# A change to a kernel

A Trainium2 kernel in raw Bass. Each change is traced through the code before it is run; then its result is given, and at the end why.

## The inputs

From the reference program:

~~~python
D_MODEL = 1024
BATCH = 1
SEQ = 256
DEPTH = 2
CTX_LEN = 256
GRID_W = 64
MLA_HEADS = 8
QK_NOPE_DIM = 64
QK_ROPE_DIM = 32
QK_HEAD_DIM = QK_NOPE_DIM + QK_ROPE_DIM
V_HEAD_DIM = 64
Q_LORA_RANK = 256
KV_LORA_RANK = 128
MLA_OUT = MLA_HEADS * V_HEAD_DIM
CONV_DIM = 512
CONV_K = 3
IN_SPLITS = [Q_LORA_RANK,
             Q_LORA_RANK + KV_LORA_RANK,
             Q_LORA_RANK + KV_LORA_RANK + QK_ROPE_DIM,
             Q_LORA_RANK + KV_LORA_RANK + QK_ROPE_DIM + CONV_DIM,
             Q_LORA_RANK + KV_LORA_RANK + QK_ROPE_DIM + 2 * CONV_DIM]
D_IN = Q_LORA_RANK + KV_LORA_RANK + QK_ROPE_DIM + 3 * CONV_DIM
KV_COL_START = Q_LORA_RANK
KV_COL_END = Q_LORA_RANK + KV_LORA_RANK + QK_ROPE_DIM
MIX_WIDTH = MLA_OUT + CONV_DIM
D_FF = 2816
N_MOD = 9
ROPE_BASE = 10000.0
EPS = 1e-6
Q_BLOCK = 128
ATTN_SCALE = 1.0 / math.sqrt(QK_HEAD_DIM)
DEPTH_2 = 1
D_MIX = D_MODEL
ML_HEADS = 4
ML_HEAD_DIM = 128
ML_WIDTH = ML_HEADS * ML_HEAD_DIM
HG_HEADS = 4
CONV_W = 3
def setup_inputs(seed=0):
    out = dict(first_inputs(seed))
    for name, value in second_inputs(seed + 1).items():
        if name != "x":
            out[name + "_2"] = value
    return out
def setup_inputs(seed=0):
    import zlib
    import numpy as np
    out = dict(_drawn_inputs(seed))
    spreads = {}
    factors = {'ctx': 3.245,
     'b_ada': 3.037,
     'q_norm_w': 8.0,
     'kv_norm_w': 8.0,
     'norm1_w_2': 2.976,
     'mlstm_norm_w_2': 14.704,
     'hgrn_lb_logits_2': 8.0,
     'hgrn_norm_w_2': 3.113,
     'norm2_w_2': 6.541}
    for name, (base, spread) in spreads.items():
        noise = np.random.default_rng([zlib.crc32(name.encode()), seed]).standard_normal(out[name].shape)
        drawn = base * np.exp(spread * noise) if base else spread * noise
        out[name] = __import__('jax').numpy.asarray(drawn.astype(out[name].dtype))
    for name, factor in factors.items():
        out[name] = (out[name] * factor).astype(out[name].dtype)
    return out
~~~

## The kernel

This version passes the check below. Parts that the changes do not touch are left out, as marked.

~~~python
from contextlib import ExitStack
import numpy as np
import concourse.bass as bass
from concourse import mybir
F32 = mybir.dt.float32
F32R = mybir.dt.float32r
U32 = mybir.dt.uint32
ACT = mybir.ActivationFunctionType
ALU = mybir.AluOpType
AX_X = mybir.AxisListType.X
P = 128
D = 1024
KC = D // P
CTX, LAT = 256, 256
T = CTX + LAT
# ... lines 16 to 19 left out
HEADS, NOPE, ROPE, VD = 8, 64, 32, 64
# ... lines 21 to 23 left out
GRID = 64
ROWS = LAT // GRID
EPS = 1e-6
SCALE = QK ** -0.5
UNIT = 2 * P
RING = 3
COLUMN_RING = 2
PAIRS = 3
N_SCALED = 3
MH = 4
# ... lines 34 to 48 left out
LEVELS = 7
# ... lines 50 to 54 left out
GROUPS = (KC, KC, FC - 2 * KC)
# ... lines 56 to 61 left out
BATCH_AT = {unit: (b, pos) for b, units in enumerate(BATCHES) for pos, unit in enumerate(units)}
# ... lines 63 to 103 left out
ORDER = _order()
# ... lines 105 to 121 left out
def build_program(nc, stream, columns_in, cond_in, x_in, ctx2_in, params_in, consts_in, out, until=None):
    with ExitStack() as stack:
# ... lines 124 to 140 left out
        scratch = sb("scratch", [P, N_SCALED + 1, T])
# ... lines 142 to 152 left out
        arena = sb("arena", [P, 2 * FC, T])
        bank = [stack.enter_context(nc.psum_tensor(f"bank{b}", [P, 512], F32)) for b in range(8)]
        sems = {}
        def sem(name):
            if name not in sems:
                sems[name] = stack.enter_context(nc.semaphore(name))
            return sems[name]
# ... lines 160 to 186 left out
        PAIR_BANKS = ((0, 1), (2, 3), (6, 7))
        ROW_BANK, TURN_BANK = 4, 5
        TURNED_BANK = (6, 7, 0, 1)
# ... lines 190 to 240 left out
        class Chain:
            def __init__(self, engine, name):
                self.engine, self.sem, self.n = engine, sem(name), 0
            def mark(self, instruction):
                self.n += 1
                instruction.then_inc(self.sem, 1)
                return self.n
            def wait(self, n):
                self.engine.wait_ge(self.sem, n)
            def link(self, instruction):
                self.wait(self.mark(instruction))
# ... lines 252 to 265 left out
        q_ml = arena[:, 6:8, :].rearrange("p a (b t) -> p (a b) t", b=2)
        k_ml, v_hg = arena[:, 8:12, :], arena[:, 16:20, :]
# ... lines 268 to 272 left out
        q_hg = arena[:, 24:26, :].rearrange("p a (b t) -> p (a b) t", b=2)
        k_hg = [arena[:, 26:30, :], arena[:, 30:34, :]]
        decay = [arena[:, 34:38, :], arena[:, 12:16, :]]
        hg_scores = arena[:, 0:4, :].rearrange("p h (c t) -> p h c t", c=2)
        hg_ctx_scores = arena[:, 4:6, :]
        hg_rows = arena[:, 24:26, :].rearrange("p a (b c v) -> p (a b) c v", b=2, c=2)
        hg_out = arena[:, 16:18, :].rearrange("p a (b t) -> p (a b) t", b=2)
        hg_sums = small[:, 56:64]
# ... lines 281 to 287 stand in the diff
        ml_out = arena[:, 14:16, :].rearrange("p a (b t) -> p (a b) t", b=2)
        ml_sums = small[:, 76:84]
        ml_rec = small[:, 64:68].rearrange("p (d b) -> p d b", d=2)
        ml_den = small[:, 68:72].rearrange("p (d b) -> p d b", d=2)
        ml_floor = small[:, 40:56].rearrange("p (d b h) -> p d b h", d=2, b=2)
        junk = [squares[:, n // 4, n % 4 * P:(n % 4 + 1) * P] for n in range(2 * MH)]
        gate_tmp = [arena[:, 2 + j, :] for j in range(3)]
        u_rows = [scaled[0:MH, 0, :], squares[0:MH, 2, :]]
        m_rows = [x[0:MH, 0, 0:CTX], x[0:MH, 1, 0:CTX]]
        floor_rows = [x[0:MH, 2, 0:CTX], x[0:MH, 3, 0:CTX]]
# ... lines 298 to 307 stand in the diff
        product_b = [arena[:, 12 + e, 0:LAT] for e in range(3)]
        def later(n):
            return not (isinstance(n, int) and n == 0)
        def spread(j, rows):
            return const("ident", j, 1, rows=rows).broadcast_to([rows, P])
        def lat_valid(direction, c):
            if direction == 0:
                return c * P, LAT
# ... lines 316 to 365 left out
        def _(pe):
            class At:
                half, turned, norms, delayed, biased = 0, 0, 0, 0, 0
            def side_sum(at, begins=True):
# ... lines 370 to 377 left out
                for kc in range(KC):
                    g = 32 * (kc % 4)
                    last = nc.tensor.matmul(bank[ROW_BANK][g:g + 32, 0:UNIT], cond[:, kc, strip], raw[at % RING][:, kc, :],
                                            start=pos == 0 and kc < 4, stop=pos == len(BATCHES[b]) - 1 and kc >= 4,
                                            skip_group_check=True)
# ... lines 383 to 397 left out
            def split_product(acc, half, operand, chunks, first_chunk=0, begins_unit=False, start=True, stop=True):
                pe.wait_ge(half_high, half + 1)
# ... lines 400 to 409 left out
                pe.wait_ge(half_ready, half + 1)
# ... lines 411 to 415 left out
            def joint_product(accs, operands, await_chunk, units=1):
                last = [None, None]
                for step in range(KC + 2):
                    for sub, kc in ((0, step), (1, step - 2)):
                        if not 0 <= kc < KC:
                            continue
                        if kc == 0:
                            pe.wait_ge(half_ready, At.half + sub + 1)
# ... lines 424 to 456 left out
            def raw_unit(name, unit, accs, start, marks, at):
# ... lines 458 to 492 left out
                if unit == 0:
# ... lines 494 to 496 left out
                    for u in range(RAW_UNITS):
                        full_wait(pe, at + u if ORDER[at + 1] not in BATCH_AT else at + 2 * u)
                        source = raw[(at + u if ORDER[at + 1] not in BATCH_AT else at + 2 * u) % RING]
# ... lines 500 to 581 left out
            def mla_and_conv(i):
# ... lines 583 to 658 left out
                for n in range(len(units) + 3):
                    if n < len(units):
                        hd, tc, keys = units[n]
# ... lines 662 to 665 left out
                        nc.tensor.matmul(bank[SCORE_BANKS[n % 3]][:, 0:keys], q_heads[0:QK, hd, tc * P:(tc + 1) * P],
                                         k_heads[0:QK, hd, 0:keys], start=True, stop=True).then_inc(sem(f"score{tag}"), 1)
                    m = n - 2
                    if 0 <= m < len(units):
                        keys = units[m][2]
# ... lines 671 to 678 left out
                    if 0 <= m < len(units) and m % 2:
                        r, keys = m // 2, units[m][2]
# ... lines 681 to 694 left out
            def projections():
# ... lines 696 to 699 left out
                gate, first = joint_product([bank[6][:, :], bank[0][:, 0:LAT]], [normed(0), normed(CTX)], await_chunk, 2)
                gate.then_inc(sem("gate_sum"), 1)
                first.then_inc(sem("projection_sum"), 1)
                def turn(n):
                    m = V_HALVES.index(n)
                    pe.wait_ge(sem("projected"), n + 1)
                    if m >= 1:
                        pe.wait_ge(sem("value_moved"), m)
# ... lines 708 to 710 left out
                for n, (name, c) in enumerate(HALVES_B):
# ... lines 712 to 715 left out
                    if n >= 4:
                        pe.wait_ge(sem("projected"), n - 3)
                    start = 0 if name in WIDE else CTX
                    split_product(bank[n % 4][:, 0:T - start], At.half, normed(start), KC, 0, n % 2 == 0)\
                        .then_inc(sem("projection_sum"), 1)
# ... lines 721 to 751 stand in the diff
                            w = hg_ctx_scores[:, hd % 2, c * LAT + b * P:c * LAT + (b + 1) * P] if c < 2 else \
                                hg_scores[:, hd, c - 2, b * P:(b + 1) * P]
                            last = nc.tensor.matmul(bank[4 + hd][:, b * P:(b + 1) * P], w, v_hg[:, c, hd * P:(hd + 1) * P], start=c == 0,
                                                    stop=c == 3, skip_group_check=True)
# ... lines 756 to 761 stand in the diff
                pe.wait_ge(sem("hg_ctx_moved"), MH)
                for d in range(2):
                    for c in range(4):
                        at = MH * (4 * d + c)
                        last = nc.tensor.matmul(bank[2][:, at:at + MH], u_rows[d][:, c * P:(c + 1) * P], const("ident", 0, MH, rows=MH),
                                                start=True, stop=True)
                    for b in range(2):
                        at = 2 * 4 * MH + MH * (2 * d + b)
                        last = nc.tensor.matmul(bank[2][:, at:at + MH], floor_rows[d][:, b * P:(b + 1) * P], const("ident", 0, MH, rows=MH),
# ... lines 771 to 777 stand in the diff
                        pe.wait_ge(sem("ml_decayed"), n - 1)
                    nc.tensor.matmul(bank[2 + d][:, 0:LAT], spread(hd, MH), m_rows[d], start=True, stop=True)\
                        .then_inc(sem("ml_max"), 1)
                def scores(hd):
                    if hd:
                        pe.wait_ge(sem("ml_weighted"), 2 * hd)
                    for c in range(4):
                        last = nc.tensor.matmul(bank[c // 2][:, c % 2 * LAT:(c % 2 + 1) * LAT], k_ml[:, hd, c * P:(c + 1) * P],
                                                q_ml[:, hd, :], start=c % 2 == 0, stop=c % 2 == 1, skip_group_check=True)
# ... lines 787 to 817 left out
            def conv_ffn():
                def pair(p):
# ... lines 820 to 831 left out
                pe.sem_inc(sem("up_moved"), 3)
# ... lines 833 to 837 left out
            pe.sem_inc(sem("pair_moved"), 3)
# ... lines 839 to 859 left out
        def _(act):
            own = Chain(act, "scalar_own")
            class At:
                half = 0
            def convert(at, sub, chunks=KC):
                buffer = At.half % 2
                full_wait(act, at)
                if At.half:
                    act.wait_ge(half_begun, At.half)
# ... lines 869 to 871 left out
            def side(b):
# ... lines 873 to 875 left out
                nc.scalar.activation(side_row[:, :], bank[ROW_BANK][:, 0:UNIT], ACT.Copy).then_inc(sem("side_row"), 1)
            def cond_silu(b):
                act.wait_ge(loaded, 48 + 16 * (b + 1))
                nc.scalar.activation(late[:, 0:2 * D], late[:, 0:2 * D], ACT.Silu).then_inc(sem("cond_rows"), 1)
# ... lines 880 to 886 left out
            def raw_high(name, kc):
                if kc == 0:
                    act.wait_ge(sem("scales_ready"), DELAYED.index(name) + 1)
# ... lines 890 to 894 left out
            def delayed_norm(name, first, second, third):
# ... lines 896 to 903 left out
                nc.scalar.activation(norm_rms[:, 0:(T - t0) // P], sum_bank(name)[:, 0:(T - t0) // P], ACT.Sqrt, bias=const("eps"),
                                     scale=1.0 / D).then_inc(sem("rms_ready"), 1)
# ... lines 906 to 911 left out
                nc.scalar.activation(norm_scale[:, t0:], sum_bank(name)[:, 0:T - t0], ACT.Copy).then_inc(sem("scale_moved"), 1)
# ... lines 913 to 936 left out
            def norm(name, squared=0, then=None):
# ... lines 938 to 942 left out
                nc.scalar.activation(norm_rms[:, 0:(T - t0) // P], bank[SUM_BANK][:, 0:(T - t0) // P], ACT.Sqrt, bias=const("eps"),
                                     scale=1.0 / D).then_inc(sem("rms_ready"), 1)
# ... lines 945 to 958 left out
            def swiglu(name, norm_name, norm_after):
                f, t0 = FFNS.index(name), START[norm_name]
                def silu(p, j):
# ... lines 962 to 1021 left out
            def mla_and_conv(i):
                tag, t0 = f"mix{i}", CTX if i == DEPTH - 1 else 0
                delayed_norm(f"norm2{i}", *(AT[f"in{i}", j] for j in range(3)))
                for n in range(16):
# ... lines 1026 to 1037 left out
                    if n == 9:
                        for j, width in ((0, QR), (1, KVR)):
                            first = t0 if j == 0 else 0
                            act.wait_ge(sem(f"latent_norm_sum{tag}"), j + 1)
                            nc.scalar.activation(latent_rms[:, j, first:], bank[j][:, 0:T - first], ACT.Sqrt, bias=const("eps"),
                                                 scale=1.0 / width).then_inc(sem(f"latent_rms{tag}"), 1)
                for n in list(range(0, 16, 2)) + list(range(16, 20)):
# ... lines 1045 to 1049 left out
                    else:
                        nc.scalar.activation(values[:, n - 16, :], acc[:, :], ACT.Copy).then_inc(sem(f"query_moved{tag}"), 1)
# ... lines 1052 to 1056 left out
                for n in range(len(units) + 2):
                    if n in CONV_STEPS[i]:
                        c = CONV_STEPS[i].index(n)
                        act.wait_ge(sem(f"conv_gated{tag}"), c + 1)
                        nc.scalar.activation(h_hi[:, 4 + c, t0:], squares[:, c, t0:], ACT.Copy).then_inc(sem(f"conv_high{tag}"), 1)
                    if n < len(units):
                        keys = units[n][2]
# ... lines 1064 to 1066 left out
                        nc.scalar.activation(probs[:, n % 3, 0:keys], bank[SCORE_BANKS[n % 3]][:, 0:keys], ACT.Exp,
                                             bias=small[:, n % 4:n % 4 + 1], scale=SCALE,
                                             accum_out=small[:, 8 + n % 4:9 + n % 4]).then_inc(sem(f"exp{tag}"), 1)
                    m = n - 2
                    if m >= 0:
                        keys = units[m][2]
# ... lines 1073 to 1078 left out
            def gate_rows():
                act.wait_ge(sem("gate_abs"), 1)
                own.link(nc.scalar.activation(gate_tmp[0], gate_tmp[0], ACT.Exp, scale=-1.0))
                nc.scalar.activation(gate_tmp[0], gate_tmp[0], ACT.Ln, bias=const("ones", 0, 1)).then_inc(sem("gate_log"), 1)
            def move(n):
# ... lines 1084 to 1105 left out
                last.then_inc(sem("projected"), 1)
            def projections():
                act.wait_ge(sem("bound_logits"), 1)
                for k in range(2):
                    own.link(nc.scalar.activation(bounds[:, k, :, :], small[:, 56:64].rearrange("p (d c) -> p d c", d=2), ACT.Sigmoid,
                                                  scale=-1.0 if k else 1.0))
                nc.scalar.activation(small[:, 33:34], bounds[:, 0, 0, 0:1], ACT.Copy).then_inc(sem("bounds"), 1)
                for n in range(len(HALVES_B) + 2):
                    if n + 1 < len(HALVES_B):
                        convert(AT["in", (n + 1) // 2], (n + 1) % 2)
                    if 1 <= n <= len(HALVES_B):
                        move(n - 1)
                    if n - 2 in V_HALVES:
                        m = V_HALVES.index(n - 2)
                        act.wait_ge(sem("value_turned"), m + 1)
# ... lines 1121 to 1156 stand in the diff
                    if hd >= 2:
                        convert(AT["out", 0], hd - 2)
                nc.scalar.activation(small[:, 72:73], const("eps"), ACT.Sqrt)
                for hd in range(MH):
                    act.wait_ge(sem("hg_out_sum"), hd + 1)
                    for b in range(2):
                        own.mark(nc.scalar.activation(junk[2 * hd + b], bank[4 + hd][:, b * P:(b + 1) * P], ACT.Square,
                                                      accum_out=hg_sums[:, 2 * hd + b:2 * hd + b + 1]))
                own.wait(own.n)
                nc.scalar.activation(hg_sums, hg_sums, ACT.Sqrt, bias=const("eps"), scale=1.0 / P).then_inc(sem("hg_rms"), 1)
            def mlstm():
                act.wait_ge(sem("u_cols"), 1)
                nc.scalar.activation(small[:, 40:56], small[:, 40:56], ACT.Exp).then_inc(sem("ml_floor"), 1)
                for n in range(2 * MH):
# ... lines 1171 to 1181 left out
                    own.wait(own.n)
# ... lines 1183 to 1189 left out
                own.wait(own.n)
                nc.scalar.activation(ml_sums, ml_sums, ACT.Sqrt, bias=const("eps"), scale=1.0 / P).then_inc(sem("ml_rms"), 1)
# ... lines 1192 to 1198 left out
            def num_out(n):
                hd, d = n // 2, n % 2
                if d == 0:
# ... lines 1202 to 1206 left out
                    own.wait(own.n)
# ... lines 1208 to 1213 left out
            def high(part, hd):
                act.wait_ge(sem(f"{part}_gated"), hd + 1)
                source, chunk = (hg_out, hd) if part == "hg" else (ml_out, MH + hd)
                nc.scalar.activation(h_hi[:, chunk, CTX:], source[:, hd, :], ACT.Copy).then_inc(sem("out_high"), 1)
            def conv_ffn():
                def move(p, j, first=False):
# ... lines 1220 to 1222 left out
                    for part in range(2):
                        source = bank[PAIR_BANKS[j][part]][:, 0:LAT]
# ... lines 1225 to 1228 left out
                def gate(p, j):
                    act.wait_ge(sem("tap"), p * N_TAPS + N_TAPS)
                    nc.scalar.activation(acc_b[j][0], acc_b[j][0], ACT.Silu).then_inc(sem("gate_b"), 1)
                def high(p, j):
                    act.wait_ge(sem("product_b"), p + 4)
                    nc.scalar.activation(hidden_hi[:, p, CTX:], product_b[j], ACT.Copy).then_inc(sem("hidden_high"), 1)
# ... lines 1235 to 1273 left out
        def _(dve):
            own = Chain(dve, "vector_own")
            class At:
                half, batches, columns = 0, 0, 0
            def convert(at, sub, chunks=KC):
                buffer = At.half % 2
                dve.wait_ge(half_high, At.half + 1)
                nc.vector.tensor_tensor(w_lo[:, buffer, 0:chunks, :], raw[at % RING][:, 0:chunks, sub * P:(sub + 1) * P],
                                        w_hi[:, buffer, 0:chunks, :].bitcast(F32), ALU.subtract).then_inc(half_ready, 1)
                At.half += 1
            def side(b):
# ... lines 1285 to 1288 left out
                bias = param("b_ada0", 2 * j, 2 * n).rearrange("p (n q) -> p n q", q=2).unsqueeze(3).broadcast_to([P, n, 2, 2])
                nc.vector.tensor_tensor(mods[0][:, 2 * j:2 * (j + n), :].rearrange("p (n q) c -> p n q c", q=2),
                                        turned, bias, ALU.add).then_inc(sem("side_done"), 1)
# ... lines 1292 to 1297 left out
            def column(n):
# ... lines 1299 to 1301 left out
                bias = param("b_mod" if name == "mod" else f"b_{name}", j, 1)
# ... lines 1303 to 1528 left out
            def mla_and_conv(i):
                tag, t0 = f"mix{i}", CTX if i == DEPTH - 1 else 0
                def delayed_latents(u=0):
                    dve.wait_ge(sem(f"latent_sum{tag}"), 2 * u + 2)
                    for sub in range(2):
                        c, first = 2 * u + sub, t0 if u == 0 else 0
                        target = latent[:, c, :] if c < 3 else q_heads[:, HEADS, :]
                        own.link(nc.vector.tensor_tensor(target[:, first:], bank[c][:, 0:T - first], norm_scale[:, first:], ALU.mult))
                        dve.wait_ge(sem("bias_moved"), DELAYED.index(f"norm2{i}") + 1)
# ... lines 1538 to 1540 left out
                        own.wait(own.n)
# ... lines 1542 to 1550 left out
                def rope(r):
# ... lines 1552 to 1560 left out
                    nc.vector.tensor_tensor(f, f, turned, ALU.add).then_inc(sem(f"roped{tag}"), 1)
# ... lines 1562 to 1589 left out
                for n in range(len(units) + 3):
                    if n < len(units):
                        keys = units[n][2]
# ... lines 1593 to 1598 left out
                    if 0 <= m < len(units):
                        keys = units[m][2]
# ... lines 1601 to 1605 left out
                    if 0 <= m < len(units) and m % 2:
                        hd, tc, _ = units[m]
                        dve.wait_ge(sem(f"attend_sum{tag}"), m // 2 + 1)
                        out_ = bank[m // 2 % 2][:, 0:P]
                        high = h_hi[:, hd // 2, tc * P:(tc + 1) * P]
                        own.link(nc.vector.tensor_copy(high, out_))
                        nc.vector.tensor_tensor(h_lo[:, hd // 2, tc * P:(tc + 1) * P], out_, high.bitcast(F32),
                                                ALU.subtract).then_inc(sem(f"attended{tag}"), 1)
# ... lines 1614 to 1618 left out
            def bounds_of_decay():
                logits = param("lb").rearrange("p (d l c) -> p d l c", d=2, l=2)
                nc.vector.tensor_tensor(small[:, 56:64].rearrange("p (d c) -> p d c", d=2), logits[:, :, 0, :], logits[:, :, 1, :],
                                        ALU.subtract).then_inc(sem("bound_logits"), 1)
# ... lines 1623 to 1625 left out
            def gate_rows(part):
# ... lines 1627 to 1630 left out
                if part == 0:
                    dve.wait_ge(sem("qk_conv"), 8)
# ... lines 1633 to 1653 left out
                else:
                    own.mark(nc.vector.tensor_copy(segments(u_rows[1], False), segments(u_back, True)))
                    for a, rows in ((maxima, m_rows), (sums, floor_rows)):
                        own.mark(nc.vector.tensor_copy(rows[0], a[0][:, CTX:]))
                        own.mark(nc.vector.tensor_copy(rows[1], a[1][:, CTX:][:, ::-1]))
                    own.wait(own.n)
                    nc.vector.memset(small[:, 39:40], 0.0).then_inc(sem("gate_rows"), 1)
            def qk_conv(group, c):
                dve.wait_ge(sem("projected"), 4 * group + c + 1)
                windows = [(q_raw[:, c, :], q_ml[:, c, :], ROWS, GRID)] if group == 0 else \
                    [(k_raw[:, c, CTX:], k_ml[:, c, CTX:], ROWS, GRID), (k_raw[:, c, 0:CTX], k_ml[:, c, 0:CTX], 1, CTX)]
                for source, target, rows, cols in windows:
                    source, target = (a.rearrange("p (r c) -> p r c", c=cols) for a in (source, target))
                    own.link(nc.vector.tensor_scalar(target, source, param("qk_conv", KC * 4 + 4 * group + c, 1), None, ALU.mult))
                    for tap, (ro, co), (ri, ci) in taps(rows, cols):
                        to = target[:, ro, co]
# ... lines 1670 to 1684 stand in the diff
                own.link(nc.vector.tensor_scalar(squares[:, 3, :], bank[6][:, :], param("gate_b"), None, ALU.add))
                for n in range(len(HALVES_B) - 1):
                    convert(AT["in", (n + 1) // 2], (n + 1) % 2)
                    if 8 <= n < 16:
                        qk_conv((n - 8) // 4, n % 4)
# ... lines 1690 to 1748 stand in the diff
                            level = LEVELS if stage == "diagonal" else stage
                            mask = const("level", level * P, P).bitcast(U32).unsqueeze(1).broadcast_to([P, MH, P])
                            last = nc.vector.copy_predicated(hg_scores[:, :, c, c * P:(c + 1) * P], mask, scores)
                        if c == 0:
# ... lines 1753 to 1771 stand in the diff
                dve.wait_ge(sem("u_turned"), 1)
                own.link(nc.vector.tensor_copy(small[:, 40:56], bank[2][:, 2 * 4 * MH:3 * 4 * MH]))
                nc.vector.tensor_copy(u_cols, bank[2][:, 0:2 * 4 * MH]).then_inc(sem("u_cols"), 1)
                dve.wait_ge(sem("u_cols"), 1)
                def mask(n):
                    hd, d = n // 2, n % 2
                    dve.wait_ge(sem("ml_max"), n + 1)
                    for c in range(2):
                        u = u_cols[:, MH * (4 * d + 2 + c) + hd:MH * (4 * d + 2 + c) + hd + 1]
                        last = nc.vector.scalar_tensor_tensor(ml_decay[d][:, 2 + c, c * P:(c + 1) * P], const("causal", d * P, P), u,
                                                              bank[2 + d][:, c * P:(c + 1) * P], ALU.add, ALU.subtract)
                        if c == 0:
                            own.mark(last)
                    own.wait(own.n)
                    last.then_inc(sem("ml_masked"), 1)
                def weigh(n):
# ... lines 1788 to 1800 left out
                    own.wait(own.n)
# ... lines 1802 to 1809 left out
                def num_out(n):
# ... lines 1811 to 1819 left out
                    if d == 1:
# ... lines 1821 to 1827 left out
                        own.wait(own.n)
                        last.then_inc(sem("ml_moved1"), 1)
                def gated(part, hd):
                    if part == "hg":
                        out_, gate, weight, turned = hg_out, g_gate, "hg_norm", bank[6 + hd // 2][:, hd % 2 * LAT:(hd % 2 + 1) * LAT]
                        dve.wait_ge(sem("hg_turned"), hd // 2 * 2 + 2)
                    else:
                        out_, gate, weight, turned = ml_out, o_gate, "ml_norm", bank[TURNED_BANK[hd]][:, 0:LAT]
                        dve.wait_ge(sem("ml_turned"), hd + 1)
                    nc.vector.scalar_tensor_tensor(out_[:, hd, :], turned, param(weight, hd, 1), gate[:, hd, :], ALU.mult, ALU.mult)                        .then_inc(sem(f"{part}_gated"), 1)
# ... lines 1838 to 1862 left out
            def out_rest(j):
                source = hg_out[:, j, :] if j < MH else ml_out[:, j - MH, :]
                dve.wait_ge(sem("out_high"), j + 1)
                nc.vector.tensor_tensor(h_lo[:, j, CTX:], source, h_hi[:, j, CTX:].bitcast(F32), ALU.subtract).then_inc(sem("mixed_b"), 1)
            def conv_ffn():
                def convolve(p, j):
                    k = 0
                    dve.wait_ge(sem("up_moved"), p + 4)
                    for tap, (ro, co), (ri, ci) in taps(ROWS, GRID):
                        for part in range(2):
                            source = raw_b[j][part].rearrange("p (r c) -> p r c", c=GRID)
# ... lines 1874 to 1890 left out
                dve.sem_inc(sem("product_b"), 3)
# ... lines 1892 to 2015 left out
    axis, half = ROPE // 2, ROPE // 4
# ... lines 2017 to 2103 left out
~~~

## The check

Each version is built for the chip and then run in the instruction-level simulator with its race detector on. The run must end, and the outputs must be finite and agree with the reference within bounds. A version can fail by a data race, a semaphore race, a deadlock, NaN or inf, wrong values, a read of memory that it has not written, or a refusal by the build. The simulator fills memory that was never written with NaN and refuses most reads of bytes that still belong to an earlier tile.

## Change 1, to the kernel above

~~~diff
--- before.py
+++ after.py
@@ -281,7 +281,11 @@
         N_FACTORS = 4
         hg_factor = [[h[:, 4 * e + 2 * part:4 * e + 2 * part + 2, :].rearrange("p a (b t) -> p (a b) t", b=2)
                       for part in range(2)] for e in range(N_FACTORS)]
-        hg_factors = [h[:, 4 * e:4 * e + 4, :] for e in range(N_FACTORS)]
+        hg_queries = [decay[d][:, :, 0:CTX] for d in range(2)]
+        hg_keys = [k_hg[d][:, :, CTX:] for d in range(2)]
+        hg_ctx_keys = [k_hg[d][:, :, 0:CTX] for d in range(2)]
+        hg_diagonal = x[:, 4:8, 0:CTX]
+        hg_totals = scratch[:, 1:3, :]
         ml_decay = [arena[:, 26 + 2 * e:28 + 2 * e, :].rearrange("p a (b t) -> p (a b) t", b=2) for e in range(2)]
         ml_weight = [arena[:, 30 + 2 * e:32 + 2 * e, :].rearrange("p a (b t) -> p (a b) t", b=2) for e in range(2)]
         ml_rows = arena[:, 12:14, :].rearrange("p a (b c v) -> p (a b) c v", b=2, c=2)
@@ -298,10 +302,10 @@
         u_cols = small[:, 0:2 * 4 * MH]
         bounds = small[:, 40:56].rearrange("p (k d c) -> p k d c", k=2, d=2)
         HALVES_B = [(name, c) for name in PROJECTIONS for c in range(4)]
-        LOG_STEPS = (16, 17, 18, 19)
+        DECAY_STEPS = (16, 17, 18, 19)
         V_HALVES = [n for n, (name, _) in enumerate(HALVES_B) if name.endswith("_v")]
         WIDE = ("ml_k", "hg_zf", "hg_zb", "ml_v", "hg_v")
-        HG_STAGES = ["ctx0", "ctx1"] + list(range(LEVELS + 1)) + ["diagonal"]
+        HG_STAGES = ["diagonal"] + list(range(LEVELS + 1))
         N_TAPS = 2 * 8
         raw_b = [[arena[:, 2 * e + part, 0:LAT] for part in range(2)] for e in range(3)]
         acc_b = [[arena[:, 6 + 2 * e + part, 0:LAT] for part in range(2)] for e in range(3)]
@@ -721,31 +725,32 @@
                     if n - 1 in V_HALVES:
                         turn(n - 1)
             def hgrn():
+                pe.wait_ge(sem("projected"), len(HALVES_B))
+                pe.wait_ge(sem("value_moved"), len(V_HALVES))
                 for n, stage in enumerate(HG_STAGES):
-                    pe.wait_ge(sem("hg_scaled"), n + 1)
-                    if stage != "diagonal":
-                        pe.wait_ge(sem("hg_query_scaled"), n + 1)
-                    q, k = hg_factor[n % N_FACTORS]
-                    if stage in ("ctx0", "ctx1"):
-                        if n == 0:
-                            pe.wait_ge(sem("projected"), len(HALVES_B))
+                    if stage == "diagonal":
+                        pe.wait_ge(sem("hg_diagonal"), MH)
+                        q, k = q_hg, hg_diagonal
+                    else:
+                        pe.wait_ge(sem("hg_query_merged"), n)
+                        pe.wait_ge(sem("hg_key_merged"), n)
+                        q, k = hg_factor[n % N_FACTORS]
+                    if n >= 2:
+                        pe.wait_ge(sem("hg_placed"), n - 1)
+                    for c in range(2):
+                        t = 1 - c if stage == LEVELS else c
                         for hd in range(MH):
-                            for c in range(2):
-                                last = nc.tensor.matmul(bank[hd][:, c * LAT:(c + 1) * LAT], k[:, hd, c * P:(c + 1) * P], q[:, hd, :],
-                                                        start=n == 0 and c == 0, stop=n == 1, skip_group_check=True)
-                    else:
-                        if n >= 4:
-                            pe.wait_ge(sem("hg_placed"), n - 3)
+                            last = nc.tensor.matmul(bank[4 + 2 * (n % 2) + c][:, hd * P:(hd + 1) * P], k[:, hd, c * P:(c + 1) * P],
+                                                    q[:, hd, t * P:(t + 1) * P], start=True, stop=True)
+                    last.then_inc(sem("hg_product"), 1)
+                def ctx_product(hd):
+                    for d in range(2):
                         for c in range(2):
-                            t = 1 - c if stage == LEVELS else c
-                            source = q_hg if stage == "diagonal" else q
-                            for hd in range(MH):
-                                last = nc.tensor.matmul(bank[4 + 2 * (n % 2) + c][:, hd * P:(hd + 1) * P], k[:, hd, c * P:(c + 1) * P],
-                                                        source[:, hd, t * P:(t + 1) * P], start=True, stop=True)
-                    last.then_inc(sem("hg_product"), 1)
-                pe.wait_ge(sem("hg_placed"), len(HG_STAGES) - 2)
-                pe.wait_ge(sem("value_moved"), len(V_HALVES))
-                for hd in range(MH):
+                            last = nc.tensor.matmul(bank[hd][:, c * LAT:(c + 1) * LAT], hg_ctx_keys[d][:, hd, c * P:(c + 1) * P],
+                                                    hg_queries[d][:, hd, :], start=d == 0 and c == 0, stop=d == 1,
+                                                    skip_group_check=True)
+                    last.then_inc(sem("hg_ctx_sum"), 1)
+                def out_product_of(hd):
                     pe.wait_ge(sem("hg_ctx_moved"), hd + 1)
                     for b in range(2):
                         for c in range(4):
@@ -756,6 +761,14 @@
                             if hd == b == c == 0:
                                 last.then_inc(half_begun, 1)
                     last.then_inc(sem("hg_out_sum"), 1)
+                pe.wait_ge(sem("hg_query_updated"), LEVELS + 1)
+                for hd in range(3):
+                    ctx_product(hd)
+                pe.wait_ge(sem("hg_placed"), len(HG_STAGES))
+                out_product_of(0)
+                ctx_product(3)
+                for hd in range(1, MH):
+                    out_product_of(hd)
             def mlstm():
                 pe.wait_ge(sem("late_consts"), 16)
                 pe.wait_ge(sem("gate_rows"), 1)
@@ -771,7 +784,7 @@
                                                 start=True, stop=True)
                 last.then_inc(sem("u_turned"), 1)
                 pe.wait_ge(sem("u_cols"), 1)
-                pe.wait_ge(sem("conv_silu"), 2)
+                pe.wait_ge(sem("conv_silu"), 3)
                 def maxima(n):
                     hd, d = n // 2, n % 2
                     if n >= 2:
@@ -1121,36 +1134,38 @@
                         target, scale = (v_ml[:, :, m, 0:P], 1.0) if m < 4 else (v_hg[:, :, m % 4 * P:(m % 4 + 1) * P], MSCALE)
                         nc.scalar.activation(target, bank[4][:, :].rearrange("p (c f) -> p c f", c=4), ACT.Copy, scale=scale)\
                             .then_inc(sem("value_moved"), 1)
-                    if n == LOG_STEPS[-1] + 1:
+                    if n == DECAY_STEPS[-1] + 1:
                         gate_rows()
-                    if n in LOG_STEPS:
+                    if n in DECAY_STEPS:
                         own.wait(own.n)
-                        d, pair = divmod(LOG_STEPS.index(n), 2)
+                        d, pair = divmod(DECAY_STEPS.index(n), 2)
                         for cc in (2 * pair, 2 * pair + 1):
-                            nc.scalar.activation(decay[d][:, cc, :], decay[d][:, cc, :], ACT.Ln, bias=bounds[:, 0, d, cc:cc + 1],
-                                                 scale=bounds[:, 1, d, cc:cc + 1]).then_inc(sem("log_decay"), 1)
+                            nc.scalar.activation(decay[d][:, cc, :], decay[d][:, cc, :], ACT.Identity, bias=bounds[:, 0, d, cc:cc + 1],
+                                                 scale=bounds[:, 1, d, cc:cc + 1]).then_inc(sem("decays"), 1)
+                    silu = n - (len(HALVES_B) - 2)
+                    if 0 <= silu < 3:
+                        act.wait_ge(sem("qk_conv"), 8)
+                        what = (q_ml, k_ml[:, 0:2, :], k_ml[:, 2:4, :])[silu]
+                        nc.scalar.activation(what, what, ACT.Silu).then_inc(sem("conv_silu"), 1)
             def hgrn():
-                for n, stage in enumerate(HG_STAGES):
-                    q, k = hg_factor[n % N_FACTORS]
-                    if stage in ("ctx0", "ctx1"):
-                        d = n
+                def blocks(a, size):
+                    return a.rearrange("p h (n two b) -> p h n two b", two=2, b=size)
+                for level in range(LEVELS + 1):
+                    n, size = level + 1, 1 << level
+                    if level == 0:
                         act.wait_ge(sem("projected"), len(HALVES_B))
-                        act.wait_ge(sem("decay_summed"), 16)
-                        own.mark(nc.scalar.activation(q, decay[d][:, :, CTX:], ACT.Exp))
-                        for hd in range(MH):
-                            total = decay[d][:, hd, CTX - 1:CTX] if d == 0 else decay[d][:, hd, 0:1]
-                            last = nc.scalar.activation(k[:, hd, :], decay[d][:, hd, 0:CTX], ACT.Exp, bias=total, scale=-1.0)
-                            own.mark(last) if hd < MH - 1 else None
+                    if n > N_FACTORS:
+                        act.wait_ge(sem("hg_product"), n - N_FACTORS + 1)
+                    q, k = (blocks(f, size) for f in hg_factor[n % N_FACTORS])
+                    for merged, sources, half_of, what in ((q, hg_queries, (1, 0), "query"), (k, hg_keys, (0, 1), "key")):
+                        act.wait_ge(sem(f"hg_{what}_updated"), level + 1)
+                        for d in range(2):
+                            last = nc.scalar.activation(merged[:, :, :, half_of[d], :], blocks(sources[d], size)[:, :, :, half_of[d], :], ACT.Copy)
+                            own.mark(last) if d == 0 else None
                         own.wait(own.n)
-                        last.then_inc(sem("hg_exp"), 1)
-                    elif stage != "diagonal":
-                        act.wait_ge(sem("hg_differences"), n - 1)
-                        nc.scalar.activation(hg_factors[n % N_FACTORS], hg_factors[n % N_FACTORS], ACT.Exp).then_inc(sem("hg_exp"), 1)
-                for what, count in ((q_ml, 4), (k_ml, 8)):
-                    act.wait_ge(sem("qk_conv"), count)
-                    nc.scalar.activation(what, what, ACT.Silu).then_inc(sem("conv_silu"), 1)
+                        last.then_inc(sem(f"hg_{what}_merged"), 1)
                 for hd in range(MH):
-                    act.wait_ge(sem("hg_product"), 2)
+                    act.wait_ge(sem("hg_ctx_sum"), hd + 1)
                     if hd >= 2:
                         act.wait_ge(sem("hg_out_sum"), hd - 1)
                     nc.scalar.activation(hg_ctx_scores[:, hd % 2, :], bank[hd][:, :], ACT.Copy).then_inc(sem("hg_ctx_moved"), 1)
@@ -1670,15 +1685,26 @@
                         own.link(nc.vector.scalar_tensor_tensor(to, source[:, ri, ci], param("qk_conv", KC * tap + 4 * group + c, 1), to,
                                                                 ALU.mult, ALU.add))
                 dve.sem_inc(sem("qk_conv"), 1)
-            def decay_sums(d, c):
+            def context_keys(d, c):
                 dve.wait_ge(sem("bounds"), 1)
                 dve.wait_ge(sem("projected"), 16)
                 own.mark(nc.vector.tensor_scalar(k_hg[d][:, c, :], k_hg[d][:, c, :], bounds[:, 1, d, c:c + 1], None, ALU.mult))
-                dve.wait_ge(sem("log_decay"), 4 * d + c + 1)
-                for s in range(2):
-                    part = decay[d][:, c, s * CTX:(s + 1) * CTX]
-                    part = part[:, ::-1] if d else part
-                    nc.vector.tensor_tensor_scan(part, part, part, 0.0, ALU.add, ALU.bypass).then_inc(sem("decay_summed"), 1)
+                dve.wait_ge(sem("decays"), 4 * d + c + 1)
+                part = decay[d][:, c, 1:CTX] if d == 0 else decay[d][:, c, 0:CTX - 1]
+                run = part[:, ::-1] if d == 0 else part
+                own.link(nc.vector.tensor_tensor_scan(run, run, run, 1.0, ALU.mult, ALU.bypass))
+                keys = hg_ctx_keys[d][:, c, 0:CTX - 1] if d == 0 else hg_ctx_keys[d][:, c, 1:CTX]
+                own.link(nc.vector.tensor_tensor(keys, keys, part, ALU.mult))
+            def first_queries(d, c):
+                dve.wait_ge(sem("projected"), 17 + c)
+                own.wait(own.n)
+                last = nc.vector.tensor_tensor(hg_queries[d][:, c, :], q_hg[:, c, :], decay[d][:, c, CTX:], ALU.mult)
+                own.mark(last)
+            def diagonal_keys(c):
+                nc.vector.tensor_tensor(hg_diagonal[:, c, :], hg_keys[0][:, c, :], hg_keys[1][:, c, :], ALU.add).then_inc(sem("hg_diagonal"), 1)
+            def first_totals(d):
+                a = decay[d][:, :, CTX:].rearrange("p h (n two) -> p h n two", two=2)
+                own.mark(nc.vector.tensor_tensor(hg_totals[:, d, :].rearrange("p (h n) -> p h n", h=MH), a[:, :, :, 0], a[:, :, :, 1], ALU.mult))
             def projections():
                 own.link(nc.vector.memset(v_ml[:, :, :, P:V1], 1.0))
                 dve.wait_ge(sem("gate_sum"), 1)
@@ -1690,59 +1716,53 @@
                     if n == 18:
                         gate_rows(0)
                     if 20 <= n < 28:
-                        decay_sums((n - 20) // 4, n % 4)
+                        context_keys((n - 20) // 4, n % 4)
                     if 21 <= n < 28:
                         gate_rows(n - 20)
+                    if 27 <= n:
+                        first_queries((n - 27) // 4, (n - 27) % 4)
+                    if 28 <= n < 32:
+                        diagonal_keys(n - 28)
+                    elif 32 <= n < 34:
+                        first_totals(n - 32)
+                    elif n == 34:
+                        own.link(nc.vector.memset(hg_scores, 0.0))
+                        dve.sem_inc(sem("hg_query_updated"), 1)
+                        dve.sem_inc(sem("hg_key_updated"), 1)
             def hgrn():
                 dve.wait_ge(sem("late_consts"), 16)
-                dve.wait_ge(sem("decay_summed"), 16)
-                dve.wait_ge(sem("qk_conv"), 8)
-                own.wait(own.n)
                 def blocks(a, size):
                     return a.rearrange("p h (n two b) -> p h n two b", two=2, b=size)
-                def differences(n):
-                    stage = HG_STAGES[n]
-                    if n >= N_FACTORS:
-                        dve.wait_ge(sem("hg_product"), n - N_FACTORS + 1)
-                    if stage == "diagonal":
-                        return
-                    size = 1 << stage
-                    q, k = (blocks(f, size) for f in hg_factor[n % N_FACTORS])
-                    f, b = (blocks(decay[d][:, :, CTX:], size) for d in range(2))
+                def totals(size):
+                    if size == 1:
+                        return [decay[d][:, :, CTX:].rearrange("p h (n two) -> p h n two", two=2) for d in range(2)]
+                    return [hg_totals[:, d, :].rearrange("p (h n two b) -> p h n two b", h=MH, two=2, b=size // 2)[:, :, :, :, 0]
+                            for d in range(2)]
+                def update(what, level):
+                    size = 1 << level
                     shape = [P, MH, LAT // (2 * size), size]
-                    last_left = f[:, :, :, 0, size - 1:size].broadcast_to(shape)
-                    first_right = b[:, :, :, 1, 0:1].broadcast_to(shape)
-                    last = None
-                    for out_, a, c in ((q[:, :, :, 1, :], f[:, :, :, 1, :], last_left), (k[:, :, :, 0, :], last_left, f[:, :, :, 0, :]),
-                                       (q[:, :, :, 0, :], b[:, :, :, 0, :], first_right), (k[:, :, :, 1, :], first_right, b[:, :, :, 1, :])):
-                        if last is not None:
-                            own.mark(last)
-                        last = nc.vector.tensor_tensor(out_, a, c, ALU.subtract)
-                    last.then_inc(sem("hg_differences"), 1)
-                def scale(n):
-                    stage = HG_STAGES[n]
-                    q, k = hg_factor[n % N_FACTORS]
-                    if stage == "diagonal":
-                        nc.vector.tensor_tensor(k, k_hg[0][:, :, CTX:], k_hg[1][:, :, CTX:], ALU.add).then_inc(sem("hg_scaled"), 1)
-                        return
-                    dve.wait_ge(sem("hg_exp"), n + 1)
-                    nc.vector.tensor_tensor(q, q, q_hg, ALU.mult).then_inc(sem("hg_query_scaled"), 1)
-                    if stage in ("ctx0", "ctx1"):
-                        last = nc.vector.tensor_tensor(k, k, k_hg[n][:, :, 0:CTX], ALU.mult)
-                    else:
-                        kb = blocks(k, 1 << stage)
-                        for d in range(2):
-                            source = blocks(k_hg[d][:, :, CTX:], 1 << stage)
-                            last = nc.vector.tensor_tensor(kb[:, :, :, d, :], kb[:, :, :, d, :], source[:, :, :, d, :], ALU.mult)
-                            if d == 0:
-                                own.mark(last)
+                    dve.wait_ge(sem(f"hg_{what}_merged"), level + 1)
                     own.wait(own.n)
-                    last.then_inc(sem("hg_scaled"), 1)
+                    for d in range(2):
+                        target, half = (hg_queries[d], 1 - d) if what == "query" else (hg_keys[d], d)
+                        part = blocks(target, size)[:, :, :, half, :]
+                        other = totals(size)[d][:, :, :, 1 - half].unsqueeze(3).broadcast_to(shape)
+                        last = nc.vector.tensor_tensor(part, part, other, ALU.mult)
+                        own.mark(last) if d == 0 else None
+                    own.wait(own.n)
+                    last.then_inc(sem(f"hg_{what}_updated"), 1)
+                def join_totals(level):
+                    if level:
+                        for what in ("query", "key"):
+                            dve.wait_ge(sem(f"hg_{what}_updated"), level + 2)
+                        t = hg_totals.rearrange("p d (m two b) -> p (d m) two b", two=2, b=1 << (level - 1))[:, :, :, 0]
+                        own.mark(nc.vector.tensor_tensor(t[:, :, 0], t[:, :, 0], t[:, :, 1], ALU.mult))
                 def place(n):
                     stage = HG_STAGES[n]
                     dve.wait_ge(sem("hg_product"), n + 1)
                     for c in range(2):
                         scores = bank[4 + 2 * (n % 2) + c][:, :].rearrange("p (h t) -> p h t", h=MH)
+                        own.wait(own.n) if n == 0 else None
                         if stage == LEVELS:
                             last = nc.vector.tensor_copy(hg_scores[:, :, c, (1 - c) * P:(2 - c) * P], scores)
                         else:
@@ -1753,19 +1773,14 @@
                             own.mark(last)
                     own.wait(own.n)
                     last.then_inc(sem("hg_placed"), 1)
-                dve.wait_ge(sem("projected"), len(HALVES_B))
-                own.link(nc.vector.memset(hg_scores, 0.0))
-                scale(0)
-                differences(2)
-                scale(1)
-                for n in range(3, len(HG_STAGES)):
-                    differences(n)
-                    scale(n - 1)
-                    if n >= 4:
-                        place(n - 2)
-                place(len(HG_STAGES) - 2)
-                scale(len(HG_STAGES) - 1)
-                place(len(HG_STAGES) - 1)
+                for level in range(LEVELS):
+                    update("query", level)
+                    update("key", level)
+                    join_totals(level)
+                    place(level)
+                update("query", LEVELS)
+                place(LEVELS)
+                place(LEVELS + 1)
                 for sub in range(2):
                     convert(AT["out", 0], sub)
             def mlstm():
~~~

### Trace

1. The hunks in order.
 - Views: `hg_factors` goes. `hg_queries` (`decay`, columns 0:256), `hg_keys` and `hg_ctx_keys` (`k_hg`), `hg_diagonal` (`x[:, 4:8, 0:CTX]`) and `hg_totals` (`scratch[:, 1:3, :]`) arrive.
 - `LOG_STEPS` becomes `DECAY_STEPS`. `HG_STAGES` becomes diagonal, 0..7, so nine stages.
 - PE `hgrn`: stage products into banks 4..7, context products into banks 0..3, with waits on `hg_diagonal`, `hg_query_merged`, `hg_key_merged`, `hg_placed` and `hg_query_updated`.
 - PE `mlstm`: `conv_silu` 2 becomes 3.
 - ACT: decays by Identity, three Silus in `projections`, merging copies into `hg_factor`.
 - DVE `projections`: `context_keys`, `first_queries`, `diagonal_keys`, `first_totals`, an early memset of `hg_scores`, two `sem_inc`.
 - DVE `hgrn`: `update`, `join_totals`, `place`.

2. Loop sizes. The Silu offset and the steps up to 34 fit 36 entries in `HALVES_B`: `for n in range(len(HALVES_B) - 1)` then ends at n=34. `first_queries((n - 27) // 4, (n - 27) % 4)` runs n=27..34, which covers d=0,1 and c=0..3. The line defining `PROJECTIONS` is left out, but the n == 34 branch agrees with 36. ACT's loop runs to n=37, so `silu` takes 0, 1, 2 at n=34, 35, 36 and `conv_silu` reaches 3, matching PE's wait.

3. Context keys. Does the key product read an unfinished scan? `own.link(nc.vector.tensor_tensor_scan(...))` waits for the whole own count, which includes the marked `tensor_scalar`, and the following multiply is linked too. `first_queries` then overwrites decay columns 0:256. Its first run, n=27, follows `context_keys(1, 3)` in the same trip and carries `own.wait(own.n)`. The reuse of those columns is ordered.

4. Diagonal. `diagonal_keys` reads `hg_keys` at n=28..31, after the last linked context step. Each increments `hg_diagonal`, giving 4, and PE waits for `MH` = 4. ACT reads `hg_keys`, and DVE later changes them only after `hg_key_merged`. `hg_diagonal` uses x chunks 4..7, apart from `m_rows` and `floor_rows` in chunks 0..3.

5. `hg_totals`. Do its bytes overlap `u_rows[0]`, `scaled[0:MH, 0, :]`? The line placing `scaled` in `scratch` is left out, so no finding rests on it. Likewise the owners of arena 0:4 before the earlier memset are partly left out. The printed `gate_tmp` there is last used by the gate steps ending at n=27.

6. Start values. At n=34 `own.link(nc.vector.memset(hg_scores, 0.0))` waits for every own mark, so the eight first queries and the totals have completed. Only then do the two `sem_inc` set `hg_query_updated` and `hg_key_updated` to 1.

7. The handshake by hand.
 - Level 0: ACT waits `hg_query_updated` >= 1 (the initial increment), copies into factor 1, and `hg_query_merged` becomes 1. DVE `update("query", 0)` waits merged >= 1, multiplies half of `hg_queries` in place, and updated becomes 2.
 - Level 3: ACT waits updated >= 4; DVE leaves it at 5.
 - Level 6: ACT waits 7; DVE leaves it at 8.
 - Level 7: ACT waits 8 and merged becomes 8. DVE `update("query", LEVELS)` waits merged >= 8, writes, and updated becomes 9.
 Keys stop at level 6, with `hg_key_updated` at 8, which is what ACT's level 7 needs. Nothing here blocks for ever.

8. Totals. `join_totals(level)` waits `level + 2` for both names, for example 3 at level 1, which update 1 has just reached. With b = 1 it joins neighbours in place at even positions. `totals(4)` then uses b = 2, index 0, which is where the joined values lie. The marked joins are awaited by `own.wait(own.n)` in the next `update`.

9. Factors. n = 5 reuses slot 1 and waits `hg_product` >= 2, so product 1, the last reader of slot 1, is finished. At n = 8 the wait is 5, covering product 4 on slot 0. Banks 4..7 alternate by n % 2, and PE at n waits `hg_placed` >= n-1, so place n-2 has left the bank pair. Reuse closes.

10. PE context products. After nine stages stands `pe.wait_ge(sem("hg_query_updated"), LEVELS + 1)`, which is 8. Which update does 8 stand for? By step 7 the count is one initial increment plus seven updates, levels 0..6. The level 7 update brings 9. `ctx_product(0)` then streams `hg_queries[d][:, hd, :]`, all 256 columns.
 `update("query", 7)` has size 128 and writes `blocks(target, 128)[:, :, :, 1 - d, :]`: columns 128:256 of `hg_queries[0]` and 0:128 of `hg_queries[1]`, for all four heads. These are bytes the context matmuls read.

11. Does something else order them? PE's last stage, n=8, waits `hg_query_merged` >= 8, `hg_key_merged` >= 8 and `hg_placed` >= 7. `hg_placed` at 7 means place(0)..place(6), and the DVE code issues `update("query", LEVELS)` after place(6), the last of the loop. Merged at 8 releases the DVE writer; it does not show that it wrote. The next DVE signal, place(7), is awaited only by `pe.wait_ge(sem("hg_placed"), len(HG_STAGES))`, after `ctx_product` 0, 1 and 2. In the other direction, the DVE update waits on nothing that PE does after product 8. So the reads of heads 0..2 and the write are unordered. The Trainium skill's overview page says engines run in parallel and meet only through semaphores, and calls unsynchronised access to the same memory a real hazard.

12. The remainder. `ctx_product(3)` follows the wait for nine places; place(7) comes after `update("query", 7)`, whose `own.wait` covers d=0; `update` itself marks d=0 alone. `last` of d=1 carries only `hg_query_updated`, but the ninth `hg_placed` increment is on a later DVE compute instruction and covers it too, so that order holds. ACT's context copies alternate on `hg_out_sum` - at hd=2 it needs 1, given by `out_product_of(0)` - and do not deadlock.

13. Weighing. The unordered pair in steps 10 and 11 exists on every schedule: the semaphore graph has no path between the level 7 query write and the context matmul reads. Stale queries would also give wrong values, but the race detector reports the unordered access during the run, before outputs are compared. The forecast is a data race on `hg_queries` between VectorE and TensorE.

Verdict before the run: it fails with a data race (chance of passing: 4 in 100).

### Result

The version failed with a data race.

~~~text
RaceCondition: Single-core race (core 0)
READ(arena) without proper synchronization with prior op WRITE(arena) which is DVE instruction #2060, but this READ is only synchronized with DVE instructions through #2059.
Prior Instruction I-20110 : DVE TensorTensor wait:S[vector_own]>=355 out=[dt.float32@arena_set+17536:[[22528, 128], [512, 4], [1, 128]]] in=[dt.float32@arena_set+17536:[[22528, 128], [512, 4], [1, 128]], dt.float32@scratch_set+512:[[2048, 128], [128, 4], [0, 128]]] op=AluOpType.mult  update:S[vector_own]++1
Current Instruction I-11541 :  PE Matmult wait:S[hg_query_updated]>=8 out=[dt.float32@bank0_set:[[512, 128], [1, 256]]] in=[dt.float32@arena_set+17408:[[22528, 128], [1, 256]], dt.float32@arena_set+13312:[[22528, 128], [1, 128]]] start_tensor_calc=True stop_tensor_calc=False tile_size=(128, 128) tile_position=(0, 0) 
~~~

## Trying a fix

Steps 10 and 11 found this. DVE #2060 writes `arena_set+17536`, columns 128:256 of `hg_queries[0]`; PE reads from `arena_set+17408` after `hg_query_updated` >= 8 and is synchronised only through #2059. PE needs count 9; no other printed wait on that semaphore is short.

~~~diff
--- before.py
+++ after.py
@@ -762,5 +762,5 @@
                                 last.then_inc(half_begun, 1)
                     last.then_inc(sem("hg_out_sum"), 1)
-                pe.wait_ge(sem("hg_query_updated"), LEVELS + 1)
+                pe.wait_ge(sem("hg_query_updated"), LEVELS + 2)
                 for hd in range(3):
                     ctx_product(hd)
~~~

One initial increment and eight query updates make 9, so the context products follow the level 7 write. No cycle arises: that update needs `place(6)` and `hg_query_merged` at 8, and ACT's level 7 needs only `hg_product` at 5 and both updated counts at 8. Nothing PE does after the new wait feeds these. What weighs against passing is a hidden second fault, such as `hg_totals` overlapping `scaled` through left-out lines, or wrong values. Chance of passing: 84 in 100.

The patched version passed the check.

The patched version passed in the simulator and was not run on a chip. The patch cures the fault: with the count at 9, every context product follows the level 7 query write. It gives up the overlap of the first three heads' context products with that update. A wait for nine `hg_placed` in front of them would also wait for `place(7)` and `place(8)`, which the context products of the first three heads do not need. The forecast's worry about `scaled` rested on left-out lines.

## Why change 1 failed

The deciding rule comes from the code's count: a wait on a shared counter covers only the updates whose increments it needs, and the initial `sem_inc` takes one of them. Before the change PE's context products read separate `hg_factor` copies, released by `hg_query_scaled` and `hg_scaled` after their last write. A chip would be exposed too, by the rule that step 11 takes from the Trainium skill: PE could multiply queries lacking the last factor.

The trace in hindsight. The forecast before the run was right. Step 10 decided it: 8 stands for the initial increment and levels 0 to 6, and step 11 found no other order.

One false detail, step 11: "The next DVE signal, place(7)". The first signal after the level 7 write is that update's own increment of `hg_query_updated` to 9, which PE never awaited; `place(7)` follows with `hg_placed` 8. The finding stands.

Step 5 rested on left-out lines, and the length 36 in step 2 was inferred. In the patched version PE awaits 9 before every context product, `ctx_product(3)` included. Its pass leaves the simulator with no objection to the `scratch` and arena reuse; it settles nothing for the chip.

To carry over. When a buffer is updated in place by levels and a semaphore starts with an initial increment, count that increment together with every update, including one issued after the loop, and compare the total with the final reader's wait, unless another signal orders the reader after the last update.
